# A change to a kernel

A Trainium2 kernel in Tile. Each change is traced through the code before it is run; then its result is given, and at the end why.

## The inputs

From the reference program:

~~~python
D_MODEL = 1024
BATCH = 1
SEQ = 256
DEPTH = 2
N_MIXERS = 2
N_ATTN_LAYERS = (DEPTH + 1) // 2
N_SSD_LAYERS = DEPTH // 2
MEM_LEN = 256
EPS = 1e-6
DA_HEAD_DIM = 64
DA_N_HEADS = D_MODEL // (2 * DA_HEAD_DIM)
DA_QK_WIDTH = DA_N_HEADS * 2 * DA_HEAD_DIM
DA_V_WIDTH = DA_N_HEADS * 2 * DA_HEAD_DIM
DA_IN_WIDTH = 2 * DA_QK_WIDTH + DA_V_WIDTH
Q_BLOCK = 128
ROPE_THETA = 10000.0
SSD_EXPAND = 2
SSD_D_INNER = SSD_EXPAND * D_MODEL
SSD_HEAD_DIM = 64
SSD_N_HEADS = SSD_D_INNER // SSD_HEAD_DIM
SSD_N_GROUPS = 8
SSD_HEADS_PER_GROUP = SSD_N_HEADS // SSD_N_GROUPS
SSD_D_STATE = 128
SSD_CONV_WIDTH = 4
SSD_CONV_DIM = SSD_D_INNER + 2 * SSD_N_GROUPS * SSD_D_STATE
SSD_IN_WIDTH = SSD_D_INNER + SSD_CONV_DIM + SSD_N_HEADS
SSD_CHUNK = 128
XA_N_HEADS = 4
XA_HEAD_DIM = D_MODEL // XA_N_HEADS
FFN_HIDDEN = 2816
kernel_name = "hybrid_diffattn_mamba2_macaron_memxattn"
~~~

The reference program's inputs, by name, type and shape:

~~~text
x: float32 [1, 256, 1024]
mem: float32 [1, 256, 1024]
positions: int32 [1, 256]
ffn1_norm: float32 [2, 1024]
ffn1_w_gate: float32 [2, 1024, 2816]
ffn1_w_up: float32 [2, 1024, 2816]
ffn1_w_down: float32 [2, 2816, 1024]
mix_norm: float32 [2, 1024]
da_w_in: float32 [1, 1024, 3072]
da_lambda_q1: float32 [1, 64]
da_lambda_k1: float32 [1, 64]
da_lambda_q2: float32 [1, 64]
da_lambda_k2: float32 [1, 64]
da_subln: float32 [1, 128]
da_w_out: float32 [1, 1024, 1024]
ssd_w_in: float32 [1, 1024, 6176]
ssd_conv_w: float32 [1, 4, 4096]
ssd_conv_b: float32 [1, 4096]
ssd_dt_bias: float32 [1, 32]
ssd_A_log: float32 [1, 32]
ssd_D: float32 [1, 32]
ssd_gnorm: float32 [1, 2048]
ssd_w_out: float32 [1, 2048, 1024]
xa_norm: float32 [2, 1024]
xa_mem_norm: float32 [2, 1024]
xa_w_q: float32 [2, 1024, 1024]
xa_w_kv: float32 [2, 1024, 2048]
xa_w_o: float32 [2, 1024, 1024]
ffn2_norm: float32 [2, 1024]
ffn2_w_gate: float32 [2, 1024, 2816]
ffn2_w_up: float32 [2, 1024, 2816]
ffn2_w_down: float32 [2, 2816, 1024]
final_norm: float32 [1024]
~~~

## The kernel

This version passes the check below. Parts that the changes do not touch are left out, as marked.

~~~python
from contextlib import ExitStack
import concourse.bass as bass
import concourse.tile as tile
from concourse import mybir
from concourse._compat import with_exitstack
F32 = mybir.dt.float32
F32R = mybir.dt.float32r
BF16 = mybir.dt.bfloat16
I32 = mybir.dt.int32
AF = mybir.ActivationFunctionType
ALU = mybir.AluOpType
AX = mybir.AxisListType
# ... lines 13 to 42 left out
def trunk(ctx, tc, a, out):
# ... lines 44 to 69 left out
    load_x(0)
    warm = slot("warm")
    nc.vector.memset(warm, 0.0)
    cst = const.tile([P, C_W - P], F32, name="cst")
    triu = cst[:, C_TRIU - P:C_TRIU]
    neghalf = const.tile([P, 16], F32, name="neghalf")
    nc.gpsimd.memset(neghalf, -0.5)
    class Pipe:
        def __init__(self):
            self.t = 0.0
            self.q = []
        def after(self, us, f):
            self.q.append((self.t + us, f))
        def pe(self, us):
            self.t += us
            while True:
                due = [e for e in self.q if e[0] <= self.t]
                if not due:
                    return
                self.run(min(due, key=lambda e: e[0]))
        def when(self, us, cond, f):
            self.after(us, lambda: f() if cond() else self.when(0.6, cond, f))
        def run(self, e):
            self.q.remove(e)
            e[1]()
        def need(self, lst, i):
            while i >= len(lst) or lst[i] is None:
                e = min(self.q, key=lambda e: e[0])
                self.t = max(self.t, e[0])
                self.run(e)
            return lst[i]
    pipe = Pipe()
    units = []
    written = []
    class W:
        def __init__(self, src, k0, nk, c0, n):
            self.src, self.k0, self.nk, self.c0, self.n = src, k0, nk, c0, n
            self.t = None
        def load(self, k=None, nk=None):
            if k is None:
                if self.t is not None:
                    return
                k, nk = 0, self.nk
            if self.t is None:
                t = wp.tile([P, 2048], F32, name="w", tag="w")
                self.t = t[:, :self.nk * self.n].rearrange("p (k c) -> p k c", c=self.n)
            r0 = (self.k0 + k) * P
            nc.sync.dma_start(self.t[:, k:k + nk, :], self.src[r0:r0 + nk * P, self.c0:self.c0 + self.n]
                              .rearrange("(k p) c -> p k c", p=P))
    class Pair:
        def __init__(self, parts, k0):
            self.parts, self.k0 = parts, k0
            self.t = None
        def load(self):
            if self.t is not None:
                return
            self.t = wp.tile([P, 2048], F32, name="w", tag="w").rearrange("p (k c) -> p k c", c=512)
            o = 0
            for src, c0, n in self.parts:
                nc.sync.dma_start(self.t[:, :, o:o + n], src[self.k0 * P:(self.k0 + 4) * P, c0:c0 + n]
                                  .rearrange("(k p) c -> p k c", p=P))
                o += n
    class Sum:
        def __init__(self, l, r, into=None):
            self.l, self.r, self.into, self.k0 = l, r, into, 0
            self.t = None
        def load(self):
            if self.t is not None:
                return
            self.l.load()
            if self.into is None:
                self.r.load()
                self.t = wp.tile([P, 2048], F32, name="w", tag="w").rearrange("p (k c) -> p k c", c=512)
            else:
                self.t = self.l.t
            w = self.r
            if self.into == "dma":
                for k in (0, 2):
                    r0 = (w.k0 + k) * P
                    nc.gpsimd.dma_start(self.t[:, k:k + 2, :], w.src[r0:r0 + 2 * P, w.c0:w.c0 + w.n]
# ... lines 150 to 156 stand in the diff
            self.hi = None
        def split(self):
            if self.hi is not None:
                return
            hi = hp.tile([P, 1024], F32R, name="whi", tag="hi")
            lo = hp.tile([P, 1024], F32R, name="wlo", tag="lo")
            ncol = sum(n for _, _, n in self.parts)
            self.hi, self.lo = (t[:, :self.nk * ncol].rearrange("p (k c) -> p k c", c=ncol) for t in (hi, lo))
            o = 0
            for w, c0, n in self.parts:
                w.load()
                src = w.t[:, self.k0 - w.k0:self.k0 - w.k0 + self.nk, c0:c0 + n]
                hv = self.hi[:, :, o:o + n]
                nc.scalar.copy(hv, src)
                self.eng.tensor_tensor(self.lo[:, :, o:o + n], src, hv.bitcast(F32), op=ALU.subtract)
                o += n
    grans = []
    done = [0]
    def ready(n):
        while done[0] < min(len(grans), n):
            grans[done[0]].split()
            done[0] += 1
    def use(gr):
        for g in gr:
            ready(g.at + AHEAD + 1)
            yield g
    def run_units():
        for gs, _ in units:
            for g in gs:
                g.at = len(grans)
                grans.append(g)
        E = mybir.EngineType
        with tc.manual_schedule(engines={E.PE, E.DVE, E.Activation, E.SP}):
            begin(first_norm)
            for gs, f in units[:2]:
                f(*gs)
        for gs, f in units[2:written[0]]:
            f(*gs)
        with tc.manual_schedule(engines={E.PE}):
            for gs, f in units[written[0]:written[1]]:
                f(*gs)
        for gs, f in units[written[1]:]:
            f(*gs)
    def mm3(o, lh, ll, rh, rl, start, stop, onto=False):
        nc.tensor.matmul(o, lhsT=lh, rhs=rh, start=start, stop=False, skip_group_check=onto)
        nc.tensor.matmul(o, lhsT=lh, rhs=rl, start=False, stop=False, skip_group_check=onto)
        nc.tensor.matmul(o, lhsT=ll, rhs=rh, start=False, stop=stop, skip_group_check=onto)
    def proj(kind, src, c0, ncol, norm, name, fins, eng=None):
        nk = 2048 // ncol
        ws = [W(src, k, nk, c0, ncol) for k in range(0, KT, nk)]
        for i, fin in enumerate(fins):
            def run(*gr, fin=fin):
                ps = v2(acc(name))
                for g in use(gr):
                    for k in range(g.nk):
                        kt = g.k0 + k
                        xh, xl = pipe.need(norm.x, kt)
                        for j in range(2):
                            js = slice(j * P, (j + 1) * P)
                            flags = (kt == 0 and j == 0, kt == KT - 1 and j == 1)
                            if kind == "a":
                                mm3(ps[:, j, :], g.hi[:, k, js], g.lo[:, k, js], xh, xl, *flags)
                            else:
                                mm3(ps[:, j, :], xh[:, js], xl[:, js], g.hi[:, k, :], g.lo[:, k, :], *flags)
                        pipe.pe(0.72)
                fin(ps)
            units.append(([Gran(k, 4, (ws[k // nk], 256 * i, 256), eng=eng if k and not i else None) for k in (0, 4)], run))
    def columns(src, c0, norm, name, fins):
        ws = [W(src, k, 4, c0, 512) for k in (0, 4)]
        out = []
        for i, fin in enumerate(fins):
            box = []
            for k0 in (0, 4):
                def step(g, fin=fin, box=box):
                    if not box:
                        box.append(v2(acc(name)))
                    for k in range(g.nk):
                        kt = g.k0 + k
                        xh, xl = pipe.need(norm.x, kt)
                        for j in range(2):
                            js = slice(j * P, (j + 1) * P)
                            mm3(box[0][:, j, :], g.hi[:, k, js], g.lo[:, k, js], xh, xl,
                                kt == 0 and j == 0, kt == KT - 1 and j == 1)
                        pipe.pe(0.72)
                    if g.k0:
                        fin(box[0])
                out.append((Gran(k0, 4, (ws[k0 // 4], 256 * i, 256)), step))
        return out
    def wide(parts, norm, name, fin, eng=None, single=False):
        ws = [[W(src, k, 4, c0, n) for k in range(0, KT, 4)] for src, c0, n in parts]
        def run(*gr):
            ps = [acc(name) for _ in range(2)]
            for g in use(gr):
                for k in range(g.nk):
                    kt = g.k0 + k
                    xh, xl = pipe.need(norm.x, kt)
                    if single and kt < 4:
                        for i, (l, r) in enumerate(((xh, g.hi), (xl, g.hi), (xh, g.lo))):
                            for t in range(2):
                                nc.tensor.matmul(ps[t], lhsT=l[:, t * P:(t + 1) * P], rhs=r[:, k, :],
                                                 start=kt == 0 and i == 0, stop=False)
                        pipe.pe(1.36)
                        continue
                    for t in range(2):
                        ts = slice(t * P, (t + 1) * P)
                        mm3(ps[t], xh[:, ts], xl[:, ts], g.hi[:, k, :], g.lo[:, k, :], kt == 0, kt == KT - 1)
                        pipe.pe(0.68)
            fin(ps)
        cut = [(k, 1) for k in range(KT)] if single else ((0, 2), (2, 2), (4, 2), (6, 2))
        units.append(([Gran(k, nk, *((w[k // 4], 0, n) for w, (_, _, n) in zip(ws, parts)),
                            eng=eng if k in ((3, 5) if single else (6,)) else None) for k, nk in cut], run))
    def stream(parts, norm, name, fin):
        ws = [Pair(parts, k) for k in range(0, KT, 4)]
        ps = []
        def step(g):
            if not ps:
                ps.extend(acc(name) for _ in range(2))
            for k in range(g.nk):
                kt = g.k0 + k
                xh, xl = pipe.need(norm.x, kt)
                for t in range(2):
                    ts = slice(t * P, (t + 1) * P)
                    mm3(ps[t], xh[:, ts], xl[:, ts], g.hi[:, k, :], g.lo[:, k, :], kt == 0, kt == KT - 1)
                    pipe.pe(0.68)
            if kt == KT - 1:
# ... lines 282 to 294 stand in the diff
        def s(i):
            return lambda k: tuple(v[:, k * P:(k + 1) * P] for v in pipe.need(mix, i))
        plan = [(x1, s(0)), (b11, a(0, 0)), (b22, s(1)), (x2, s(2)), (b21, a(0, 1)), (x3, s(3)), (x4, a(1, 1))]
        out = []
        for i in order:
            w, lhs = plan[i]
            for k0 in (0, 2):
                def step(g, i=i, lhs=lhs, k0=k0):
                    if not k0:
                        banks[i] = banks[ONTO[i]] if i in ONTO else acc("seven")
                    for k in range(k0, k0 + 2):
                        lh, ll = lhs(k)
                        mm3(banks[i], lh, ll, g.hi[:, k - k0, :], g.lo[:, k - k0, :], k == 0 and i < 2, k == 3, onto=i in ONTO)
                        pipe.pe(0.68)
                    if k0:
                        for w in {0: (x2, x3), 3: (x4,)}.get(i, ()):
                            w.load()
                        after(i, banks)
                out.append((Gran(w.k0 + k0, 2, (w, 0, 512)), step))
        return out
    def share(hosts, s, counts):
        out, hosts = [], list(hosts)
        for i, n in enumerate(counts):
            out += hosts[:n] + s[2 * i:2 * i + 2]
            hosts = hosts[n:]
        return out + hosts
    def weave(steps):
        def run(*gr):
            for g, (_, f) in zip(use(gr), steps):
                f(g)
        units.append(([g for g, _ in steps], run))
    def down(src, half, ks, lhs, banks, first, last):
        def step(g):
            if not banks:
                banks.extend(acc("out") for _ in range(2))
            for k in range(g.nk):
                kt = g.k0 + k
                for t in range(2):
                    xh, xl = pipe.need(lhs, kt)
                    ts = slice(t * P, (t + 1) * P)
                    mm3(banks[t], xh[:, ts], xl[:, ts], g.hi[:, k, :], g.lo[:, k, :], kt == first, kt == end)
                    pipe.pe(0.68)
                if kt == end:
                    last(half, banks)
        end = ks[-1][0] + ks[-1][1] - 1 if last else -1
        return [(Gran(k, 2, (w, 0, 512)), step) for w in [W(src, k0, nk, half * 512, 512) for k0, nk in ks]
                for k in range(w.k0, w.k0 + w.nk, 2)]
    def out_b(src, nkt, lhs, fin, order, hooks={}):
        banks = [[], []]
        first, last = order[0], order[-1] + 3
        def run(*gr, half):
            if not banks[half]:
                banks[half] += [acc("out") for _ in range(2)]
            for g in use(gr):
                for k in range(g.nk):
                    kt = g.k0 + k
                    for t in range(2):
                        xh, xl = pipe.need(lhs, kt)
                        ts = slice(t * P, (t + 1) * P)
                        mm3(banks[half][t], xh[:, ts], xl[:, ts], g.hi[:, k, :], g.lo[:, k, :], kt == first, kt == last)
                        pipe.pe(0.68)
                    if kt == last:
                        fin(half, banks[half])
        for half, k0 in [(c, k) for k in order for c in range(2)]:
            if (half, k0) in hooks:
                units.append(([], hooks[half, k0]))
            w = W(src, k0, 4, half * 512, 512)
            for k in range(k0, k0 + 4, 2):
                units.append(([Gran(k, 2, (w, 0, 512))], lambda *gr, half=half: run(*gr, half=half)))
    def split_act(dst_hi, dst_lo, src, scale):
        if not isinstance(src, (list, tuple)):
            dst_hi, dst_lo, src, scale = [dst_hi], [dst_lo], [src], [scale]
        for h_, s_, c_ in zip(dst_hi, src, scale):
            nc.scalar.activation(h_, s_, AF.Copy, scale=c_)
        for h_, l_, s_, c_ in zip(dst_hi, dst_lo, src, scale):
            nc.vector.scalar_tensor_tensor(l_, s_, c_, h_.bitcast(F32), op0=ALU.mult, op1=ALU.subtract)
    def rpow(src, scale, n, name, eps=EPS):
        m = sm.tile([P, 16], F32, name="msq", tag="msq")
        nc.vector.tensor_scalar(m[:, :n], src, scale, eps, op0=ALU.mult, op1=ALU.add)
        c = sm.tile([P, 16], F32, name=name, tag=name)
        nc.gpsimd.tensor_tensor(c[:, :n], m[:, :n], neghalf[:, :n], op=ALU.pow)
        return c
    def combine(y, out, waits, pre=()):
# ... lines 378 to 380 left out
        def mix(i, l, r, op):
# ... lines 382 to 391 left out
        steps = [*pre, lambda: mix(0, part(1, 0), part(1, 1), ALU.subtract), lambda: cut(0),
                 lambda: mix(2, 0, part(0, 0), ALU.subtract), lambda: mix(1, 2, part(0, 1), ALU.add), lambda: cut(1),
                 lambda: cut(2), lambda: mix(3, part(0, 0), part(1, 0), ALU.subtract), lambda: cut(3)]
        for f, w in zip(steps, waits):
            pipe.after(w, f)
    class Norm:
# ... lines 398 to 407 left out
        def square(self, c):
# ... lines 409 to 412 left out
            if self.n == 2:
                s = sm.tile([P, 16], F32, name="nsum", tag="nsum")
                nc.vector.tensor_tensor(s[:, 0:2], self.ss[:, 0:2], self.ss[:, 2:4], op=ALU.add)
# ... lines 416 to 431 left out
        def put(self, k, *pss):
# ... lines 433 to 435 left out
            if self.mixes:
                if units and self is not first_norm:
# ... lines 438 to 443 left out
        def blocks(self):
# ... lines 445 to 448 left out
            def full(p):
                for j in range(2):
                    xh, xl = self.x[2 * p + j]
                    nc.vector.tensor_tensor(v2(self.y[p])[:, j, :], xh.bitcast(F32), xl.bitcast(F32), op=ALU.add)
# ... lines 453 to 457 left out
        def add(self, c):
# ... lines 459 to 465 left out
    def upd(scale, norm):
        def fin(c, ps):
            for t in range(2):
                if scale == 1.0:
                    nc.vector.tensor_tensor(h[t][c], ps[t], h[t][c], op=ALU.add)
                else:
                    nc.vector.scalar_tensor_tensor(h[t][c], ps[t], scale, h[t][c], op0=ALU.mult, op1=ALU.add)
            norm.add(c)
        return fin
    cols0 = const.tile([P, KT + 1], F32, name="cols0")
    def begin(norm):
# ... lines 477 to 506 left out
        def second():
# ... lines 508 to 512 left out
        pipe.after(2.7, second)
# ... lines 514 to 516 left out
    first_norm = nrm = Norm(cols0, mixes=True)
# ... lines 518 to 560 left out
    def mem_prep():
# ... lines 562 to 566 left out
        nc.vector.tensor_tensor(mss[:, 4:6], mss[:, 0:2], mss[:, 2:4], op=ALU.add)
        nc.vector.tensor_scalar(mcol[:, 2:4], mss[:, 4:6], 1.0 / D, EPS, op0=ALU.mult, op1=ALU.add)
# ... lines 569 to 586 left out
    def lam_col():
# ... lines 588 to 590 left out
        nc.vector.tensor_reduce(lam[:, 0:2], pr, axis=AX.X, op=ALU.add)
# ... lines 592 to 597 left out
    def rope_tables():
# ... lines 599 to 610 left out
        for step in (2.0 ** 19, 2.0 ** 7, 2.0 ** -5):
            big = 1.5 * 2.0 ** 23 * step
            part = work("part", S)
            v.tensor_scalar(part, rest, big, big, op0=ALU.add, op1=ALU.subtract)
# ... lines 615 to 621 left out
            v.tensor_scalar(k, f, 12582912.0, 12582912.0, op0=ALU.add, op1=ALU.subtract)
            v.tensor_tensor(f, f, k, op=ALU.subtract)
            v.scalar_tensor_tensor(f, part, c2, f, op0=ALU.mult, op1=ALU.add)
            if first:
                v.scalar_tensor_tensor(tot, part, c3, f, op0=ALU.mult, op1=ALU.add)
                first = False
            else:
                v.scalar_tensor_tensor(f, part, c3, f, op0=ALU.mult, op1=ALU.add)
                v.tensor_tensor(tot, tot, f, op=ALU.add)
        v.scalar_tensor_tensor(tot, rest, 1.0 / TWO_PI, tot, op0=ALU.mult, op1=ALU.add)
        k = work("whole2", S)
        v.tensor_scalar(k, tot, 12582912.0, 12582912.0, op0=ALU.add, op1=ALU.subtract)
        v.tensor_tensor(tot, tot, k, op=ALU.subtract)
        neg = work("neg", S)
        v.scalar_tensor_tensor(neg, tot, -1.0, tot, op0=ALU.mult, op1=ALU.max)
        v.tensor_scalar(neg, neg, -1.0, 0.25, op0=ALU.mult, op1=ALU.add)
        v.tensor_scalar(tot, tot, TWO_PI, 3.1415925, op0=ALU.mult, op1=ALU.min)
        v.tensor_scalar(tot, tot, -3.1415925, None, op0=ALU.max)
        nc.scalar.activation(cos.rearrange("p t f -> p (t f)"), neg, AF.Sin, scale=TWO_PI)
        nc.scalar.activation(sin.rearrange("p t f -> p (t f)"), tot, AF.Sin)
    def ffn_hidden(nm, l, norm, fin, tail, extra=None):
        hid = [None] * NHT
        box = {}
        def gated(c, ps, n):
            def run():
                box[c] = [work("gs") for _ in range(2)]
                for t in range(2):
                    nc.scalar.activation(box[c][t][:, :n], ps[t][:, :n], AF.Silu, scale=norm.col[:, t:t + 1])
            return run
        def gate_fin(c):
            def fin(ps):
                if c == 0:
                    pipe.after(T["gate"], gated(c, ps, 512))
                else:
                    gated(c, ps, 512)()
            return fin
        def up_fin(c, o=0, n=512):
            def fin(ps):
                if o:
                    gated(c, ps, n)()
                us = box.pop(c)
                for t in range(2):
                    nc.vector.scalar_tensor_tensor(us[t][:, :n], ps[t][:, o:o + n], norm.col[:, t:t + 1], us[t][:, :n],
                                                   op0=ALU.mult, op1=ALU.mult)
                pipe.after(T["hid"], lambda: turn(c, us, n))
                extras(c)
            return fin
        def extras(c):
            for i in (2 * c, 2 * c + 1):
                if extra and i in extra:
                    extra[i]()
        def seven_fin(c):
            us, t = {}, {}
            def after(i, b):
                v = nc.vector
                def copy():
                    t[i] = work(f"p{i}")
                    nc.scalar.copy(t[i], b[i])
                def c12():
                    us[0] = t[3]
                    v.tensor_tensor(us[0], b[2], t[3], op=ALU.subtract)
                    nc.scalar.copy(b[2], t[1])
                    nc.scalar.activation(us[0], us[0], AF.Silu, scale=norm.col[:, 0:1])
                def c22():
                    us[1] = t[0]
                    v.tensor_tensor(t[0], t[0], b[5], op=ALU.subtract)
                    nc.scalar.activation(t[0], t[0], AF.Silu, scale=norm.col[:, 1:2])
                    if c == 4:
                        extras(6)
                def up(r):
                    v.scalar_tensor_tensor(us[r], b[i], norm.col[:, r:r + 1], us[r], op0=ALU.mult, op1=ALU.mult)
                    if r:
                        pipe.after(T["hid"], lambda: turn(c, [us[0], us[1]], 512))
                        extras(c)
                pipe.after(0.7, {0: copy, 1: copy, 3: copy, 2: c12, 5: c22, 4: lambda: up(0), 6: lambda: up(1)}[i])
            return after
        def turn(c, us, n):
            for i in range(0, n // P, 2):
                tp = v2(small_ps("htp"))
                for j in range(2):
                    for t in range(2):
                        nc.tensor.transpose(tp[:, j, t * P:(t + 1) * P], us[t][:, (i + j) * P:(i + j + 1) * P], ident)
                hi = v2(slot("hid_hi", F32R))
                lo = v2(slot("hid_lo", F32R))
                nc.scalar.copy(hi, tp)
                nc.vector.tensor_tensor(lo, tp, hi.bitcast(F32), op=ALU.subtract)
                for j in range(2):
                    hid[4 * c + i + j] = (hi[:, j, :], lo[:, j, :])
        wg, wu = a[nm + "_w_gate"][l], a[nm + "_w_up"][l]
        wide([(wg, 0, 512)], norm, "gate", gate_fin(0), **({} if units else dict(single=True, eng=nc.gpsimd)))
        c = HID // 512
        half = stream([(wg, c * 512, 256), (wu, c * 512, 256)], norm, "gateup", up_fin(c, 256, 256))
        five, six = [0, 1, 1, 1, 1, 0, 1], [1, 1, 1, 1, 1, 0, 1]
# ... lines 715 to 721 stand in the diff
        wd = a[nm + "_w_down"][l]
        def part(half, ps):
            def go():
                for t in range(2):
                    nc.vector.scalar_tensor_tensor(h[t][half], ps[t], 0.5, h[t][half], op0=ALU.mult, op1=ALU.add)
            pipe.after(0.7, go)
        d0 = down(wd, 0, [(0, 4), (20, 2), (4, 4), (8, 4), (12, 4), (16, 4)], hid, [], 0, fin)
        d1 = down(wd, 1, [(0, 4), (20, 2), (4, 4), (8, 4)], hid, [], 0, part)
        for i, j in ((0, 2), (2, 3), (3, 5), (5, 7)):
# ... lines 731 to 737 stand in the diff
        tail = tail(hid, wd)
        weave(steps + d0[7:9] + tail[:1] + d0[9:] + tail[1:])
    def ffn(nm, l, norm, nxt, extra=None):
        fin = upd(0.5, nxt)
        ffn_hidden(nm, l, norm, fin, lambda hid, wd: down(wd, 1, [(12, 4), (16, 4)], hid, [], 12, fin), extra)
    def diff_attention(norm, nxt, kv):
        w_in = a["da_w_in"][0]
        tab = {}
        qk = {}
        ats = {}
        ot = [None] * 8
        held = []
        def tables():
            t = const.tile([P, 6, 32], F32, name="cossinr")
            for i in range(2):
                nc.vector.tensor_scalar(t[:, i, :], cos[:, i, :], norm.col[:, i:i + 1], None, op0=ALU.mult)
                nc.vector.tensor_scalar(t[:, 2 + i, :], sin[:, i, :], norm.col[:, i:i + 1], None, op0=ALU.mult)
            nc.vector.tensor_scalar(t[:, 4:6, :], t[:, 2:4, :], -1.0, None, op0=ALU.mult)
            tab["t"] = t
        def rope(ps, key):
            b4 = [P, 8, 2, 32]
            r = "p (h x f) -> p h x f"
            rot = []
            for t in range(2):
                c, s, n = (tab["t"][:, i + t, :] for i in (0, 2, 4))
                x = ps[t].rearrange(r, x=2, f=32)
                t1, t2 = slot("rt1"), slot("rt2")
                nc.vector.tensor_tensor(t1.rearrange(r, x=2, f=32), x, c.unsqueeze(1).unsqueeze(1).broadcast_to(b4), op=ALU.mult)
                o = t2.rearrange(r, x=2, f=32)
                b3 = [P, 8, 32]
                nc.vector.tensor_tensor(o[:, :, 0, :], x[:, :, 1, :], n.unsqueeze(1).broadcast_to(b3), op=ALU.mult)
                nc.vector.tensor_tensor(o[:, :, 1, :], x[:, :, 0, :], s.unsqueeze(1).broadcast_to(b3), op=ALU.mult)
                nc.gpsimd.tensor_tensor(t1, t1, t2, op=ALU.add)
                rot.append(t1)
            def turn():
                for i in range(2):
                    tp = v2(small_ps("qkt"))
                    for j in range(2):
                        for t in range(2):
                            f = (2 * i + j) * P
                            nc.tensor.transpose(tp[:, j, t * P:(t + 1) * P], rot[t][:, f:f + P], ident)
                    q = v2(slot("qk"))
                    nc.scalar.copy(q, tp)
                    qk[key[0], 2 * key[1] + i] = q
                if key[0] == "k":
                    for i in range(4):
                        pipe.after(T["probs"][i], lambda i=i: probs(2 * key[1] + i // 2, i % 2))
            pipe.after(T["rot"], turn)
        def proj_fin(key):
            def fin(ps):
                if key == ("k", 1):
                    kv.fetch()
                if not tab:
                    def late():
                        tables()
                        rope(ps, key)
                    pipe.after(T["gate"], late)
                    return
                rope(ps, key)
            return fin
        def probs(c, j):
            q, k = qk["q", c], qk["k", c]
            st = sm.tile([P, 16], F32, name="st", tag="st")
            ps = []
            sc = [acc("sc") for _ in range(2)]
            rows = [slice(64 * b, 64 * b + 64) for b in range(2)]
            for b, r in enumerate(rows):
                nc.tensor.matmul(sc[b][:, 0:128], lhsT=q[r, j, 0:128], rhs=k[r, j, 0:128], start=True, stop=False)
            for b, r in enumerate(rows):
                nc.tensor.matmul(sc[b][:, 128:384], lhsT=q[r, j, 128:256], rhs=k[r, j, :], start=False, stop=False)
            for b in range(2):
                nc.tensor.matmul(sc[b].rearrange("p (i k) -> p i k", k=P)[:, 0:3:2, :], lhsT=id_bf, rhs=mask_bf,
                                 start=False, stop=True)
            for b in range(2):
                s = sc[b]
                nc.vector.tensor_reduce(st[:, 2 * b:2 * b + 1], s[:, 0:128], axis=AX.X, op=ALU.max, negate=True)
                nc.vector.tensor_reduce(st[:, 2 * b + 1:2 * b + 2], s[:, 128:384], axis=AX.X, op=ALU.max, negate=True)
                nc.vector.tensor_scalar(st[:, 4 + 2 * b:6 + 2 * b], st[:, 2 * b:2 * b + 2], 0.125, None, op0=ALU.mult)
                p = work("p", 384)
                nc.scalar.activation(p[:, 0:128], s[:, 0:128], AF.Exp, scale=0.125,
# ... lines 818 to 823 left out
            for qb, sl in ((0, slice(0, 128)), (1, slice(128, 384))):
                nc.vector.tensor_scalar(ps[0][:, sl], ps[0][:, sl], st[:, 12 + qb:13 + qb], None, op0=ALU.mult)
                nc.vector.scalar_tensor_tensor(ps[0][:, sl], ps[1][:, sl], st[:, 14 + qb:15 + qb], ps[0][:, sl],
                                               op0=ALU.mult, op1=ALU.add)
# ... lines 828 to 878 left out
        out_b(a["da_w_out"][0], KT, ot, upd(1.0, nxt), (0, 4), {(0, 0): kv.fetch, (0, 4): kv.mix})
# ... lines 880 to 885 left out
    class MemKV:
# ... lines 887 to 897 left out
        def mix(self):
# ... lines 899 to 931 left out
    def cross_attention(l, norm, kv, nxt):
# ... lines 933 to 1009 left out
        weave(share(q, seven((wkv, 1024), (wkv, 1536), kv.x, kv.s, mv_fin()), [2, 1, 1, 2, 1, 1, 0]))
        out_b(a["xa_w_o"][l], KT, ot, upd(1.0, nxt), (4, 0))
    def ssd(norm, nxt, kv):
# ... lines 1013 to 1048 left out
        def dt_steps(pd):
# ... lines 1050 to 1054 left out
            for t in range(2):
                v.tensor_tensor(xd[:, t, :], pd[t], dtb, op=ALU.add)
            v.scalar_tensor_tensor(u, xd, -1.0, xd, op0=ALU.mult, op1=ALU.min)
            tc.keep_in_program_order(nc.scalar.activation(nega, alog, AF.Exp))
            def second():
                nc.scalar.activation(u, u, AF.Exp)
                pipe.after(1.0, third)
            def third():
                v.tensor_scalar(s, u, 2.0, None, op0=ALU.add)
# ... lines 1064 to 1067 left out
                for c in (15, 13, 11, 9, 7, 5, 3):
                    v.scalar_tensor_tensor(dt, dt, 2.0 / c, s2, op0=ALU.add, op1=ALU.mult)
                v.scalar_tensor_tensor(dt, dt, 2.0, s, op0=ALU.add, op1=ALU.mult)
                v.scalar_tensor_tensor(dt, xd, 0.0, dt, op0=ALU.max, op1=ALU.add)
# ... lines 1072 to 1075 left out
            pipe.after(1.0, second)
# ... lines 1077 to 1114 left out
        def conv(ps, ch, name, wait):
# ... lines 1116 to 1124 left out
            def others(j):
                for k in (2, 1, 0):
                    d = 3 - k
                    v.scalar_tensor_tensor(o[:, j, d:], ps[:, j, :S - d], tap(k, j), o[:, j, d:],
                                           op0=ALU.mult, op1=ALU.add)
# ... lines 1130 to 1132 left out
        def silu2(dst, src, keep, eng):
            th = work("th")
            if isinstance(src, list):
                for t in range(2):
                    nc.scalar.activation(th[:, t * S:(t + 1) * S], src[t], AF.Tanh, scale=0.5)
                for t in range(2):
                    v.scalar_tensor_tensor(dst[:, t, :], th[:, t * S:(t + 1) * S], 1.0, src[t], op0=ALU.add, op1=ALU.mult)
            else:
                th = v2(th)
                nc.scalar.activation(th, src, AF.Tanh, scale=0.5)
                eng.scalar_tensor_tensor(dst, th, 1.0, keep, op0=ALU.add, op1=ALU.mult)
# ... lines 1144 to 1158 left out
        def group(g):
# ... lines 1160 to 1209 left out
            def inner():
# ... lines 1211 to 1218 left out
                def go():
# ... lines 1220 to 1222 left out
                    v.tensor_tensor(s["y"], py, s["xn"], op=ALU.add)
                    pipe.when(3.2, lambda: "zs" in s, state)
                pipe.after(evac, go)
            def state():
# ... lines 1227 to 1231 left out
                def gate():
                    yo = work("yo", S)
                    v.scalar_tensor_tensor(r4(yo), r4(pof), 0.5, b4(eacs[:, hs]), op0=ALU.mult, op1=ALU.mult)
                    v.tensor_tensor(y[:, 1, :], y[:, 1, :], yo, op=ALU.add)
# ... lines 1236 to 1284 left out
        out_b(a["ssd_w_out"][0], 16, yt, upd(1.0, nxt), (0, 4, 8, 12), {(1, 4): kv.fetch, (0, 8): kv.prep, (1, 8): kv.mix})
        written.append(len(units))
    def last(norm):
# ... lines 1288 to 1300 left out
        def evac(o, t, q):
            yv = y[t][q // 2][:, q % 2 * 256:q % 2 * 256 + 256]
            nc.vector.scalar_tensor_tensor(yv, o, 0.5, yv, op0=ALU.mult, op1=ALU.add)
# ... lines 1304 to 1306 left out
            if q == 2:
                nc.vector.tensor_reduce(fss[:, 8 + t:9 + t], fss[:, 4 * t:4 * t + 3], axis=AX.X, op=ALU.add)
                nc.vector.tensor_scalar(fss[:, 8 + t:9 + t], fss[:, 8 + t:9 + t], 1.0 / D, EPS,
                                        op0=ALU.mult, op1=ALU.add)
            rc = fss[:, 12 + t:13 + t]
            if q == 3:
                nc.vector.scalar_tensor_tensor(fss[:, 10 + t:11 + t], fss[:, 4 * t + 3:4 * t + 4], 1.0 / D,
                                               fss[:, 8 + t:9 + t], op0=ALU.mult, op1=ALU.add)
# ... lines 1315 to 1379 left out
    data = {nm: np.ascontiguousarray(p[nm]) for nm in _INS}
# ... lines 1381 to 1398 left out
def kernel(**inputs):
# ... lines 1400 to 1403 left out
    for nm, v in _pack(inputs).items():
        arrays[f"in_{nm}_dram"] = v
        aps[nm] = nc.dram_tensor(f"in_{nm}_dram", v.shape, mybir.dt.from_np(v.dtype), kind="ExternalInput").ap()
# ... lines 1407 to 1411 left out
~~~

## The check

Each version is built for the chip and then run in the instruction-level simulator with its race detector on. The run must end, and the outputs must be finite and agree with the reference within bounds. A version can fail by a data race, a semaphore race, a deadlock, NaN or inf, wrong values, a read of memory that it has not written, or a refusal by the build. The simulator fills memory that was never written with NaN and refuses most reads of bytes that still belong to an earlier tile. Tile gives a tile its slot at its first write; tiles of one tag take their slots in the order in which the code first writes them, while other ready work may be reordered; a deadlock over slots is found when the kernel is built. The race detector takes semaphore waits and drains, with what follows from them, as order. Queue order serves between TensorE's matmuls and transposes, except in the row-tile case below; on another engine it does not order a compute instruction's write after an earlier compute instruction's read, whatever the distance. It also counts as data races, when nothing orders them, two engines on one PSUM bank and 32-partition quadrant, reads included; two matmuls from different row tiles of one tiling mode into one bank and quadrant; and two Pool instructions in which different Q7 cores both read or both write the same 16 partitions, the cores being counted from each operand's start partition. A wait on an engine's compute instruction covers its earlier compute instructions. Most reads of SBUF or PSUM bytes last written under another tensor's name are refused, padding included.

## Change 1, to the kernel above

~~~diff
--- before.py
+++ after.py
@@ -150,7 +150,11 @@
                                         .rearrange("(k p) c -> p k c", p=P), accum_op=ALU.add)
             else:
                 w.load()
-                nc.vector.tensor_tensor(self.t, self.l.t, w.t, op=ALU.add)
+                if self.into == "dve":
+                    nc.vector.tensor_tensor(self.t, self.l.t, w.t, op=ALU.add)
+                    return
+                for k in range(4):
+                    nc.gpsimd.tensor_tensor(self.t[:, k, :], self.t[:, k, :], w.t[:, k, :], op=ALU.add)
     class Gran:
         def __init__(self, k0, nk, *parts, eng=None):
             self.k0, self.nk, self.parts, self.eng = k0, nk, parts, eng or nc.vector
@@ -282,13 +286,13 @@
                 fin(ps)
         return [(Gran(k, 2, (ws[k // 4], 0, 512)), step) for k in (0, 2, 4, 6)]
     ONTO = {2: 0, 4: 0, 3: 1, 5: 1, 6: 1}
-    def seven(b1, b2, x, mix, after, order=(0, 1, 2, 3, 5, 4, 6), second="dma"):
+    def seven(b1, b2, x, mix, after, order=(0, 1, 2, 3, 5, 4, 6), second="dma", third="dma"):
         b11, b21 = (W(b1[0], k, 4, b1[1], 512) for k in (0, 4))
         b12, b22 = (W(b2[0], k, 4, b2[1], 512) for k in (0, 4))
         x1 = Sum(b11, b12)
         x2 = Sum(x1, b22, second)
         x4 = Sum(x2, b21, "dma")
-        x3 = Sum(b12, b22, "dma")
+        x3 = Sum(b12, b22, third)
         banks = {}
         def a(t, h):
             return lambda k: tuple(v[:, t * P:(t + 1) * P] for v in pipe.need(x, 4 * h + k))
@@ -715,7 +719,7 @@
         if norm is first_norm:
             wide([(wu, 0, 512)], norm, "up", up_fin(0))
             n = half + stream([(wg, 512, 512)], norm, "gate", gate_fin(1)) + stream([(wu, 512, 512)], norm, "up", up_fin(1))
-            counts = {2: [5, 1, 1, 1, 1, 1, 1], 3: [1, 1, 2, 1, 1, 1, 1], 4: [1, 1, 1, 1, 1, 1, 1]}
+            counts = {2: [5, 1, 2, 1, 1, 0, 1], 3: [1, 1, 2, 1, 1, 1, 1], 4: [1, 1, 1, 1, 1, 1, 1]}
         else:
             n = stream([(wu, 0, 512)], norm, "up", up_fin(0)) + half
             counts = {1: six, 2: five, 3: six, 4: five}
@@ -731,7 +735,8 @@
             n += d0[i:j] + d1[i:j]
         steps = []
         for c, k in counts.items():
-            s = seven((wu, c * 512), (wg, c * 512), norm.x, norm.s, seven_fin(c), (1, 0, 3, 2, 5, 4, 6), "dve")
+            s = seven((wu, c * 512), (wg, c * 512), norm.x, norm.s, seven_fin(c), (1, 0, 3, 2, 5, 4, 6), "dve",
+                      "pool" if norm is first_norm else "dma")
             steps += share(n[:sum(k)], s, k)
             n = n[sum(k):]
         assert not n
~~~

### Trace

1. The diff, hunk by hunk.
   - `Sum.load`: the old single `nc.vector.tensor_tensor(self.t, self.l.t, w.t)` is now guarded by `self.into == "dve"` with a `return`. Anything else in that `else` arm runs four `nc.gpsimd.tensor_tensor` adds on `[128, 512]` fp32 slices. Buffers: tiles of tag `w` (`[P, 2048]` F32) in pool `wp`.
   - `seven`: new parameter `third="dma"`, used for `x3 = Sum(b12, b22, third)`.
   - `ffn_hidden` counts: `counts[2]` goes from `[5,1,1,1,1,1,1]` to `[5,1,2,1,1,0,1]`.
   - The call of `seven` in `ffn_hidden` passes `third="pool"` for `first_norm` and `"dma"` otherwise.
   No bank, shape or hand-written semaphore is altered.

2. Values that `into` can take. The constructor has `into=None`. The instances in `seven` are `x1 = Sum(b11, b12)` with None, `x2 = Sum(x1, b22, second)` with "dma" or "dve", `x4` with "dma", and `x3` with "dma" or "pool". The arms at the bottom of `load` are `if self.into == "dma"` and `else`. The `else` stands at the indent of that `if`, so it receives None, "dve" and "pool". Before the change it served None and "dve" with one form, `self.t = self.l.t + w.t`, which is right for both because its left input is `self.l.t`.

3. The "dve" case, for x2 in `ffn_hidden`. `self.t = self.l.t` is set, which is x1's tile. `w = self.r` is b22, and `w.load()` issues its DMA if it was not loaded. The vector add has output and first input on the same tile, elementwise, and then returns. The instruction is the one from before, so nothing moved here.

4. The "pool" case, for x3 of c = 2, 3, 4 under `first_norm`. `self.l.load()` leaves b12 loaded, `self.t = self.l.t` is b12's tile, and `w.t` is b22's. For k = 0 the add is `b12[:, 0, :] += b22[:, 0, :]`, 512 fp32 per partition; k = 1, 2, 3 do the rest up to element 2047. Are the operands legal for Pool? All are SBUF fp32 on 128 partitions from partition 0; the Trainium skill's GPSIMD reference bars PSUM for this engine. Each Q7 core keeps its own 16 partitions in all four adds, so no two different cores meet on a partition group. The bytes of b12 and b22 come from their DMAs under those tiles' names. x1 has to read b12 before this overwrite: the order is `(1, 0, 3, 2, 5, 4, 6)`, and x3 loads at x1's second step (`{0: (x2, x3), 3: (x4,)}`), after x1's splits were written. Tile tracks that write after read across engines. This case closes.

5. The None case, for x1. Trace it line by line.
   - `self.l.load()` loads b11 into its tile.
   - `if self.into is None:` is true, so `self.r.load()` loads b12, and `self.t = wp.tile([P, 2048], F32, name="w", tag="w").rearrange(...)` makes a third tile.
   - `w = self.r`, which is b12.
   - `if self.into == "dma"` is false, so the `else` arm runs and `w.load()` returns at once.
   - `if self.into == "dve"` is false, because None is not "dve"; no `return` happens.
   - The loop at k = 0 issues `nc.gpsimd.tensor_tensor(self.t[:, 0, :], self.t[:, 0, :], w.t[:, 0, :], op=ALU.add)`.
   Who wrote `self.t[:, 0, :]` before this read? The tile was created two statements earlier, and no DMA, memset or copy targets it. The former first write was the vector add from `self.l.t`, and it is gone for this value. b11's tile is no longer an operand at all.

6. Could x1's tile be written elsewhere before the loop? `Gran.split` calls `w.load()` and then only reads `w.t` through `nc.scalar.copy(hv, src)` and the subtract. x2 writes x1's tile, but only in x2's own `load`, whose first act is `self.l.load()`, hence after x1's loop. So no writer comes first. The same holds for k = 1, 2 and 3: slice k is read unwritten each time, all 2048 elements per partition.

7. Is x1 really loaded? In the plan, index 0 is `(x1, s(0))`. Each index becomes `Gran(w.k0 + k0, 2, (w, 0, 512))`, and its `split` calls `w.load()`. Every use of `seven` in `ffn_hidden` does this, and so does the memory projection `seven((wkv, 1024), (wkv, 1536), ...)`. The fault is met in the first feed-forward block already, at c = 2.

8. What does the read find? Tag `w` rotates over the slots of `wp`, and by c = 2 many weight tiles have been loaded, the wide gate and up and the streams among them. If the slot was used before, its bytes belong to an earlier tile and the simulator refuses the read. If it is a fresh slot, the bytes are the NaN fill of never-written memory. Both are reads of memory that this tile never wrote.

9. The counts. Old: 5+1+1+1+1+1+1 = 11. New: 5+1+2+1+1+0+1 = 11. `n[:sum(k)]` takes the same number, and `assert not n` keeps its meaning. `share` with a count of 0 inserts `hosts[:0]`, an empty list, and still two of the fourteen seven-steps. Seven counts match seven products. Only the position of one host step shifts, and the slot order of tag `hi` shifts with it. The depth of `wp` is in the omitted lines, so a slot cycle cannot be decided there; nothing printed shows one.

10. Weighing. The Pool form of x3 is sound as printed and the counts balance. The None case is certain on every schedule: x1's sum accumulates onto a tile that nothing wrote, at the first `seven` of the first feed-forward block. A race is not the first event, since the missing item is a writer rather than an order. NaN or wrong values would only follow if the read were allowed. The forecast is a refused read of unwritten or stale tile bytes.

Verdict before the run: it reads memory that it has not written, or goes out of bounds (chance of passing: 2 in 100).

### Result

The version read memory that it had not written, or went out of bounds.

~~~text
RuntimeError: Attempt to read data for sbuf tensor w_586 (id: 142) accessed memory that's potentially conflicting with
  - w_142 (line 114, id: 42)
~~~

## Trying a fix

Step 5 found it: `w_586` fits the sum tile first touched by a Pool read, and `w_142`, made at line 114 in `W.load`, is the earlier slot owner of step 8. None needs its vector add from `self.l.t` back; testing for "pool" mends every `seven` at once.

~~~diff
--- before.py
+++ after.py
@@ -151,5 +151,5 @@
             else:
                 w.load()
-                if self.into == "dve":
+                if self.into != "pool":
                     nc.vector.tensor_tensor(self.t, self.l.t, w.t, op=ALU.add)
                     return
~~~

With None and "dve" both on the vector add, x1's tile is first written from b11 and b12, while only x3 reaches the Pool loop, whose tile b12 holds DMA data. The risk is a slot cycle in `wp`, whose depth is not printed, now that x1's add is on the Vector engine and reads b11 again, beside the Pool adds on b12 and the shifted host step in `counts[2]`. The counts still total 11 and the host order is kept, so passing is likely. Chance of passing: 88 in 100.

The patched version passed the check.

The run confirms that the patch cures the fault and that the version builds and ends within bounds; it was not run on a chip. The slot cycle that the forecast feared did not appear. No order is added, and of the change only the Pool loop for the None case is given up, which was the fault: x3 keeps its Pool adds under `first_norm`, and `counts[2]` keeps its new form. Neither of these hunks was tested alone, so neither is proven separately.

## Why change 1 failed

The rule is the check's own: most reads of a tile's bytes are refused unless they were last written under its own name. Before the change the vector add protected x1's fresh tile by taking its first input from `self.l.t`, so the add was itself the tile's first write.

By the code a chip would be harmed too (not run): old slot contents would be added to b12 and b11 would be left out, giving a wrong product operand.

The trace in hindsight. The forecast was right, and by the real cause. Step 5 decided it, with step 6 excluding an earlier writer and step 8 naming the stale-slot refusal. Step 9 is false in "Only the position of one host step shifts": the running host totals go from 5, 6, 7, 8, 9, 10, 11 to 5, 6, 8, 9, 10, 10, 11, so the 8th, 9th and 10th host steps each move one product earlier. Step 6 omits x4, which also writes x1's tile through x2, but later, so its conclusion stands. Step 4 is false in placing the write to b12 after x1's read "across engines": in change 1 as it was run, both x1's add and x3's adds are on Pool, and only in the patched version are they on the Vector engine and Pool. The pass of the patched version settles step 9's open doubt about a slot cycle for that version, and shows the Pool adds of step 4 passing in the simulator. Which `seven` gave the refused tile is not shown by the message.

To carry over. When a shared `else` arm is split by a mode flag, list every value the flag can take, the default None included. For each value that gets an in-place form, check that its output tile is an already written one and not a fresh tile.
